# A change to a kernel

A Trainium2 kernel in raw Bass. Each change is traced through the code before it is run; then its result is given, and at the end why.

## The inputs

From the reference program:

~~~python
D_MODEL = 1024
BATCH = 1
SEQ = 128
DEPTH = 2
DEC_BATCH = 1
DEC_SEQ = 256
PAST_LEN = 128
GRID_W = 64
HEAD_DIM = 64
DIFF_HEADS = 4
GQA_HEADS = 8
GQA_KV_HEADS = 2
GQA_GROUP = GQA_HEADS // GQA_KV_HEADS
DIFF_WIDTH = DIFF_HEADS * 2 * HEAD_DIM
GQA_WIDTH = GQA_HEADS * HEAD_DIM
KV_WIDTH = GQA_KV_HEADS * HEAD_DIM
MIX_WIDTH = DIFF_WIDTH + GQA_WIDTH
IN_COLS = 3 * DIFF_WIDTH + GQA_WIDTH + 2 * KV_WIDTH
IN_SPLITS = (DIFF_WIDTH, 2 * DIFF_WIDTH, 3 * DIFF_WIDTH,
             3 * DIFF_WIDTH + GQA_WIDTH, 3 * DIFF_WIDTH + GQA_WIDTH + KV_WIDTH)
D_FF = 2816
N_EXPERTS = 8
TOP_K = 2
N_DENSE = (DEPTH + 1) // 2
N_MOE = DEPTH // 2
Q_BLOCK = 128
ROPE_THETA = 10000.0
EPS = 1e-6
DEEPNORM_ALPHA = (2 * DEPTH) ** 0.25
DEEPNORM_BETA = (8 * DEPTH) ** -0.25
kernel_name = "hybrid_diffusion_diffattn_gqa_moe_step"
~~~

The reference program's inputs, by name, type and shape:

~~~text
x_prompt: float32 [1, 128, 1024]
x_sample: float32 [1, 256, 1024]
cache_a_k: float32 [1, 2, 128, 4, 2, 64]
cache_a_v: float32 [1, 2, 128, 4, 128]
cache_b_k: float32 [1, 2, 128, 2, 64]
cache_b_v: float32 [1, 2, 128, 2, 64]
c: float32 [1, 1024]
c_ctx: float32 [1024]
w_ada: float32 [2, 1024, 6144]
b_ada: float32 [2, 6144]
w_in: float32 [2, 1024, 2304]
w_out: float32 [2, 1024, 1024]
diff_lambda: float32 [2, 4, 64]
diff_subln: float32 [2, 128]
qk_norm_gain: float32 [2, 2, 64]
ln_gain: float32 [2, 2, 1024]
ln_bias: float32 [2, 2, 1024]
w_ffn_gate: float32 [1, 1024, 2816]
w_ffn_up: float32 [1, 1024, 2816]
w_ffn_down: float32 [1, 2816, 1024]
w_router: float32 [1, 1024, 8]
w_moe_gate: float32 [1, 8, 1024, 2816]
w_moe_up: float32 [1, 8, 1024, 2816]
w_moe_down: float32 [1, 8, 2816, 1024]
~~~

## The kernel

This version passes the check below. Parts that the changes do not touch are left out, as marked.

~~~python
import math
from contextlib import ExitStack
import numpy as np
import concourse.bass as bass
from concourse import mybir
F32 = mybir.dt.float32
F32R = mybir.dt.float32r
I32 = mybir.dt.int32
ALU = mybir.AluOpType
ACT = mybir.ActivationFunctionType
AX = mybir.AxisListType.X
P = 128
D = 1024
KD = D // P
DEPTH = 2
NT = 3
# ... lines 17 to 24 left out
FC = 256
# ... lines 26 to 31 left out
TOKENS = NT * P
# ... lines 33 to 42 left out
C_ID, C_UP, C_ONES = 0, 128, 256
# ... lines 44 to 47 left out
C_IOTA = 984
SLOTS = 992
HALF_SLOTS = SLOTS // 2
C_PART = C_IOTA + HALF_SLOTS
# ... lines 52 to 54 left out
C_END = C_ORDER + 3 * 8
SLOTS_PADDED = 1152
FS = 512
NSUPER = 6
HALVES = 33
AHEAD = 16
GRANULES = 33
GU_GRANULES = 22
D_GRANULES = 10
LOADS = 4
# ... lines 65 to 69 left out
T_KIND, T_BASE, T_REST, T_PART, T_ROW, T_EVEN, T_ODD = [TABLE * k for k in range(7)]
ROWS_MAX = 1248
STORES = 48
WIDEST = 320
HI_SLOTS = 7
SUBS = 66
RAWS = 7
RESTS = 22
# ... lines 78 to 84 stand in the diff
    if tail:
        out.append((tail, P * groups, 2 * groups, 0))
    if partner:
        out.append((partner, WIDEST, 2 * groups + (tail > 0), 1))
    return out
def steps_of(blocks, paired):
    out = []
    for n, (at, sc, role) in enumerate(supers_of(paired)):
# ... lines 93 to 95 left out
        halves = [[(n, at, sc, b, h) for b in full] for h in range(2 if sc < NSUPER - 1 else 1)]
        small = [(n, at, sc, b, 0) for b in small]
# ... lines 98 to 100 left out
def is_split(ng):
    return ng in (1, 2)
def subs_of(steps, blocks):
    out, place = [], {}
    last = {step[0:1] + step[4:5]: k for k, step in enumerate(steps) if blocks[step[3]][0] == 0}
    for k in range(1, len(steps) + 1):
        new = []
        for kind, m, count in (("gu", k, 4), ("d", k - 1, 2)):
            if 0 < m < len(steps):
                n, at, sc, b, h = steps[m]
                if blocks[b][0] == 0 and (kind, n, h) not in place:
                    new.append(((last[n, h] + (kind == "d"), kind == "d"), kind, count, n, at, sc, h))
        for _, kind, count, n, at, sc, h in sorted(new):
            place[kind, n, h] = len(out)
            out += [(kind, k, n, at, sc, h, j) for j in range(count)]
# ... lines 116 to 126 left out
def part_view(parts, sub):
    kind, _, _, at, sc, h, j = sub
    if kind == "d":
        pos, r = d_granule(at, sc, 2 * h + j)
    elif sc < NSUPER - 1:
        return parts[(at + j) % GRANULES][2].rearrange("p (q f) -> p q f", q=4)[:, :, FC * h:FC * h + FC]
    else:
        pos, r = at + j // 2, j % 2
    return parts[pos % GRANULES][r].rearrange("p (q f) -> p q f", q=4)
def half_view(buffers, pos, r):
    at = (2 * (pos % GRANULES) + r) % HALVES
    return buffers[:, D * at:D * at + D]
def whole_view(buffers, pos):
    at = 2 * (pos % GRANULES) % HALVES
    return buffers[:, D * at:D * at + 2 * D]
def sub_view(buffers, sub):
    kind, _, _, at, sc, h, j = sub
    if kind == "d":
        pos, r = d_granule(at, sc, 2 * h + j)
        return pos, half_view(buffers, pos, r).rearrange("p (q f) -> p q f", q=4)
    if sc < NSUPER - 1:
        pos = at + j
        return pos, whole_view(buffers, pos).rearrange("p (q f) -> p q f", q=4)[:, :, FC * h:FC * h + FC]
    pos = at + j // 2
# ... lines 151 to 154 left out
def gu_granule(at, sc, kc):
    return (at + kc // 2, kc % 2) if sc < NSUPER - 1 else (at + kc // 4, kc % 4)
# ... lines 157 to 159 left out
    sc, q = divmod(pos, 6)
    kind = "gu" if q < (4 if sc < NSUPER - 1 else 2) else "d"
# ... lines 162 to 165 left out
def tail_tokens(tail):
    return {0: 0, 1: 32, 2: 64}[tail]
# ... lines 168 to 188 left out
    pos = np.arange(2 * P)
# ... lines 190 to 215 left out
def build(nc, x_prompt, x_sample, cache_a_k, cache_a_v, cache_b_k, cache_b_v, c, c_ctx, w_ada,
# ... lines 217 to 220 left out
    with ctx:
# ... lines 222 to 227 left out
        def sem(name):
            return ctx.enter_context(nc.semaphore(name))
# ... lines 230 to 237 left out
        ring = sb_pieces(["ring"], [HALVES * D], F32, False)[0]
# ... lines 239 to 249 left out
        cst, cst_parts = sb_two("cst", [P, C_END])
        x = sb("x", [P, NT, D])
        hT, hT_parts = sb_two("hT", [P, KD, TOKENS])
# ... lines 253 to 292 left out
        where = sb("where", [P, NT, 2])
# ... lines 294 to 296 left out
        base = sb("base", [P, NE])
# ... lines 298 to 318 left out
        proj_in_hi = scratch_parts[:, 5632:8704].rearrange("p (k t) -> p k t", k=KD)
        pT = scratch[:, 7168:8704].rearrange("p (s c k) -> p s c k", s=2, c=2)
        hid_e = cst[:, C_IOTA:C_IOTA + 512].rearrange("p (s f) -> p s f", s=2)
        hidT_e = cst[:, C_COS:C_COS + 512].rearrange("p (s f) -> p s f", s=2)
# ... lines 323 to 327 left out
        o_flat = o[:, :, :].rearrange("p i d -> p (i d)")
        ffn_in_hi = o_parts[:, :, :].rearrange("p i d -> p (i d)").rearrange("p (k t) -> p k t", k=KD)
        ln_par = o_flat[:, 0:2 * D].rearrange("p (a d) -> p a d", a=2)
        mixed = o_flat[:, 2 * D:3 * D]
        early_rows = small[:, 0:D]
        hT_hi = o_parts[:, :, :].rearrange("p i d -> p (i d)")[:, 0:2 * D].rearrange("p (k t) -> p k t", k=KD)
# ... lines 334 to 337 left out
        ln_par_end = [half_view(ring, 17, 0), half_view(ring, 17, 1)]
        mixed_end = hT[:, :, :].rearrange("p k t -> p (k t)")[:, 0:D]
        turned = small[:, 0:4 * NE * NE].rearrange("p (n a e) -> p n a e", n=4, a=NE)
        compared = small[:, 4 * NE * NE:6 * NE * NE].rearrange("p (n a e) -> p n a e", n=2, a=NE)
        in_turn = small[:, 6 * NE * NE:7 * NE * NE].rearrange("p (a e) -> p a e", a=NE)
        before = small[:, 7 * NE * NE:8 * NE * NE].rearrange("p (a e) -> p a e", a=NE)
        rope_a = o_flat[:, 0:512]
        rope_b = o_flat[:, 512:1024]
# ... lines 346 to 351 stand in the diff
        h_table = nc.dram_tensor("h_table", (SLOTS_PADDED, D), F32, kind="Internal").ap()
        x_kept = nc.dram_tensor("x_kept", (P, NT * D), F32, kind="Internal").ap()
        y_rows = nc.dram_tensor("y_rows", (ROWS_MAX + 4 * P, D), F32, kind="Internal").ap()
        ps = ctx.enter_context(nc.psum_tensor("ps", [P, 8, 512], F32))
        ident = cst[:, C_ID:C_ID + P]
# ... lines 357 to 372 left out
        xT_mm = sem("xT_mm")
# ... lines 374 to 395 left out
        gu_mm = sem("gu_mm")
# ... lines 397 to 414 left out
        chosen_ready = sem("chosen_ready")
        prefix_mm = sem("prefix_mm")
        sched_ready = sem("sched_ready")
# ... lines 418 to 423 stand in the diff
        x_back = sem("x_back")
        rows_landed = sem("rows_landed")
        base_turned = sem("base_turned")
        base_act = sem("base_act")
        base_dve = sem("base_dve")
# ... lines 429 to 431 left out
        ring_landed = [sem(f"ring_landed{k}") for k in range(GRANULES)]
        gu_freed = sem("gu_freed")
# ... lines 434 to 445 left out
        rows_cleared = sem("rows_cleared")
# ... lines 447 to 455 left out
        def ada_piece(l, j):
            src = w_ada[l].rearrange("(p k) n -> p k n", k=KD)[:, :, 512 * j:512 * j + 512]
# ... lines 458 to 501 left out
        def ffn_part(q):
            ch, part = divmod(q, 3)
# ... lines 504 to 512 left out
        def expert_loop(eng, at_top, run):
# ... lines 514 to 520 left out
            with nc.body(f"{name}_top", valid_engines=on):
                t = nc.snap(count, min_val=0, max_val=NE - 1)
                variant = eng.value_load(sched[0:1, bass.ds(t + T_KIND, 1)], min_val=0, max_val=last)
                def hint(lo, hi):
# ... lines 525 to 528 left out
                    with eng.If(variant < mid + 1):
                        hint(lo, mid)
                    with eng.If(variant > mid):
                        hint(mid + 1, hi)
                hint(0, last)
                at_top(t, variant)
                tested = list(range(len(SINGLES), last + 1)) + list(range(len(SINGLES)))
                for k in tested[:-1]:
                    eng.br_eq(variant, k, on_true=f"{name}_size{k}", on_false=f"{name}_not{k}").branch_hint(ahead[k])
                    nc.switch_bb(f"{name}_not{k}")
                eng.br(f"{name}_size{tested[-1]}").branch_hint(ahead[tested[-1]])
            for k, (ng, tail, partner) in enumerate(VARIANTS):
                with nc.body(f"{name}_size{k}", valid_engines=on):
                    back = eng.mark_branch_hint_location()
                    top = NE - 2 if partner else NE - 1
                    run(nc.snap(count, min_val=0, max_val=top), ng, tail, partner)
# ... lines 545 to 551 left out
        def _(sp):
# ... lines 553 to 556 left out
            for k, ((kind, src, w), release) in enumerate(gu_plan):
# ... lines 558 to 565 left out
                else:
                    load_chunk(slot, w_ffn_gate[0], w_ffn_up[0], src)
                    for ch in ([] if src == 0 else [src - 1] if src < NCH - 1 else [src - 1, src]):
                        if ch == 0:
                            sp.wait_ge(out_mm, 6)
                        if ch >= D_SLOTS:
                            sp.wait_ge(chunk_done, ch - D_SLOTS + 1)
                        sp.dma_start(down_view(ch % D_SLOTS), down_src(w_ffn_down[0], ch)).then_inc(
# ... lines 574 to 580 stand in the diff
                    for a, src in enumerate((w_moe_gate[0, e], w_moe_up[0, e])):
                        sp.dma_start(whole_view(ring, pos).rearrange("p (k a f) -> p k a f", k=nk, a=2)[:, :, a, :],
                                     src.rearrange("(k p) f -> p k f", p=P)[:, nk * q:nk * q + nk, FS * sc:FS * sc + w]
                                     ).then_inc(landed, 16)
                else:
                    for f in range(2):
                        r0 = FS * sc + FC * q + P * f
                        sp.dma_start(half_view(ring, pos, f), w_moe_down[0, e][r0:r0 + P, :]).then_inc(landed, 16)
            def freed(t, pos):
                kind, _, _, k = granule_of(pos)
                if kind == "gu":
                    sp.wait_ge(gu_freed, t * GU_GRANULES + (k + 1))
                elif pos == GRANULES - 1:
# ... lines 594 to 596 left out
            def experts_of(t):
                return [sp.value_load(sched[0:1, bass.ds(t + at, 1)], min_val=0, max_val=NE - 1)
                        for at in (T_EVEN, T_ODD)]
# ... lines 600 to 608 left out
            with nc.Fori(0, NE - 1, engines=[sp.engine], hint_back_edge=True) as t:
                now = experts_of(t)
                for pos in range(AHEAD, GRANULES):
# ... lines 612 to 614 left out
                for pos in range(AHEAD):
                    freed(t, pos + GRANULES - AHEAD)
                    load_granule(then, pos)
            now = experts_of(NE - 1)
            for pos in range(AHEAD, GRANULES):
# ... lines 620 to 627 left out
        def _(pool):
# ... lines 629 to 653 left out
            pool.dma_start(cond_raw[:, 0, :], c_ctx.rearrange("(p k) -> p k", k=KD)).then_inc(cond_loaded, 16)
            pool.dma_start(cond_raw[:, 1, :], c[0].rearrange("(p k) -> p k", k=KD)).then_inc(cond_loaded, 16)
            pool.wait_ge(pads_cleared, 2)
            pool.dma_start(bada[0:12, :], b_ada[0].rearrange("(j n) -> j n", n=512)).then_inc(bada_loaded, 16)
            pool.dma_start(cst[:, :], consts).then_inc(first_loaded, 16)
# ... lines 659 to 661 left out
            for l in range(DEPTH):
# ... lines 663 to 667 left out
                pool.wait_ge(qkv_copied, 15 * l + 15)
                pool.dma_start(new_a_k[0, l].rearrange("t h c d -> t (h c d)"), qkv[:, 0, AK:AV]).then_inc(stored, 16)
                pool.dma_start(new_a_v[0, l].rearrange("t h d -> t (h d)"), qkv[:, 0, AV:BQ]).then_inc(stored, 16)
# ... lines 671 to 686 stand in the diff
                pool.wait_ge(x_ready, 6 * l + 3)
                if l == 0:
                    pool.wait_ge(ada_mm, 12)
                    pool.dma_start(bada[0:12, :], b_ada[1].rearrange("(j n) -> j n", n=512)).then_inc(bada_loaded, 16)
# ... lines 691 to 696 stand in the diff
            pool.wait_ge(slots_ready, 1)
            for i, n in ((2, 4), (0, 6), (1, 6)):
                pool.wait_ge(hTok_copied, n)
                for a in range(2):
                    pool.indirect_dma_start(h_table[:, :], bass.IndirectOffsetOnAxis(ap=slot_at[:, i, a:a + 1], axis=0),
                                            h_rows[:, i, :], None).then_inc(rows_scattered, 16)
# ... lines 703 to 707 left out
            for i in range(NT):
                if i:
                    pool.wait_ge(folded, 2 * i)
                pool.indirect_dma_start(early_rows, None, y_rows[0:ROWS_MAX, :],
                                        bass.IndirectOffsetOnAxis(ap=row_at[:, 0, i:i + 1], axis=0)
                                        ).then_inc(early_landed[i], 16)
            pool.wait_ge(gu_freed, (NE - 1) * GU_GRANULES + granule_of(18)[3] + 1)
# ... lines 715 to 717 left out
            for i in range(NT):
                pool.indirect_dma_start(late_rows[:, i, :], None, y_rows[0:ROWS_MAX, :],
                                        bass.IndirectOffsetOnAxis(ap=row_at[:, 1, i:i + 1], axis=0)
# ... lines 721 to 734 left out
        def _(act):
# ... lines 736 to 760 left out
            def split_ffn_weight(q):
                ch, part = divmod(q, 3)
                value, _, hi = ffn_part(q)
                if part < 2:
                    k = dense_gu + ch
                    act.wait_ge(gu_landed[gu_slot[k]], gu_value[k])
                    if ch >= 2:
                        act.wait_ge(gu_mm, NT * (ch - 1))
# ... lines 769 to 773 left out
            def copy_columns(j):
                act.wait_ge(ada_expanded, 16 + j + 1)
                act.activation(mod[:, j // 2, 4 * (j % 2):4 * (j % 2) + 4, :],
                               ps[:, piece_bank(1, j), 0:8].rearrange("p (k a) -> p k a", a=2), ACT.Identity,
                               bias=cst[:, C_ONES:C_ONES + 1] if j >= 2 else 0.0).then_inc(ada_exp_copied, 1)
            def modulate_tile(l, i):
# ... lines 780 to 789 left out
                act.activation(hi[:, :, P * i:P * i + P], hT[:, :, P * i:P * i + P], ACT.Copy).then_inc(input_hi, 1)
            def modulate(l, which):
                h = l
                hi = None if which else proj_in_hi
                for kc in range(KD):
                    if kc % 2:
                        if hi is not None:
                            act.wait_ge(hT_dve, 4 * h + kc // 2 + 1)
                            act.activation(hi[:, kc, :], hT[:, kc, :], ACT.Copy).then_inc(input_hi, 1)
                        continue
                    act.wait_ge(xT_mm, 8 * h + kc + 1)
# ... lines 801 to 807 left out
                    if hi is not None:
                        act.wait_ge(hT_act, 4 * h + kc // 2 + 1)
                        act.activation(hi[:, kc, :], hT[:, kc, :], ACT.Copy).then_inc(input_hi, 1)
# ... lines 811 to 865 left out
            def silu(s, k, w):
                act.wait_ge(gu_mm, s + 1)
# ... lines 868 to 939 left out
            for n, k in enumerate(HALF_ORDER):
                act.wait_ge(hTok_mm, n + 1)
                act.activation(h_rows[:, k // 2, 512 * (k % 2):512 * (k % 2) + 512], ps[:, 1 + k, :],
                               ACT.Copy).then_inc(hTok_copied, 1)
# ... lines 944 to 964 stand in the diff
            def expert(t, ng, tail, partner):
                turns = 2 if partner else 1
                s0 = t * STEPS + DENSE
                blocks = blocks_of(ng, tail, partner)
# ... lines 969 to 972 left out
                def silu_step(k):
                    _, _, sc, b, _ = steps[k]
                    rows, f = step_shape(sc, blocks[b][0])
                    act.wait_ge(gu_mm, s0 + (k + 1))
# ... lines 977 to 985 left out
                in_parts = split_steps(steps, blocks) if is_split(ng) else []
                subs = subs_of(steps, blocks)[0] if is_split(ng) else []
                seen = set()
                def split_high(i):
                    pos, raw = sub_view(ring, subs[i])
                    if pos not in seen:
                        seen.add(pos)
                        act.wait_ge(ring_landed[pos % GRANULES], t * 32 + 32 * (pos // GRANULES + 1))
# ... lines 994 to 1003 left out
                if turns > (ng > 0):
                    act.wait_ge(sched_ready, 1).then_inc(hT_hi_ready, turns - (ng > 0))
                for i in subs_before(1):
                    split_high(i)
                for k in range(1 if ng else 0, len(steps) + 1):
                    if k:
                        copy_turned(k - 1)
                    if k < len(steps):
                        ahead = subs_before(k + 1)
                        early = ahead[:2] if len(ahead) > 2 else []
                        for i in early:
                            split_high(i)
# ... lines 1016 to 1026 stand in the diff
                if partner:
                    act.wait_ge(base_turned, t + 2).then_inc(base_act, 1)
                    base_columns(t + turns + 1)
                else:
                    with act.If(t < NE - 1):
                        base_columns(t + turns + 1)
                if partner:
                    act.wait_ge(rest_turned, t + 2).then_inc(rest_act, 1)
                if ng == 0:
                    act.wait_ge(rest_turned, t + 1).then_inc(rest_act, 1)
                rows = [act.value_load(sched[0:1, bass.ds(t + (T_ROW + role), 1)], min_val=0, max_val=ROWS_MAX)
# ... lines 1038 to 1055 left out
                for b, (kind, _, _, role) in enumerate(blocks):
                    tall = {0: P, 1: 32, 2: 64}[kind]
                    row = rows[role] + (0 if role else P * b)
                    act.dma_start(y_rows[bass.ds(row, tall), :], y_sb[0:tall, b, :]).then_inc(rows_out, 16)
# ... lines 1060 to 1062 left out
            def first_silu(t, variant):
                with act.If(variant > 1):
                    act.wait_ge(rest_turned, t + 1)
                    for q in range(2):
                        ins = act.activation(hT[:, 0:4, P + P * q:2 * P + P * q],
                                             ps[:, 2 * q, :].rearrange("p (k t) -> p k t", k=4), ACT.Copy)
                    ins.then_inc(rest_act, 1)
                    act.wait_ge(base_act, t + 1)
                    act.wait_ge(base_dve, t + 1)
                    act.wait_ge(rest_act, t + 1)
                    act.wait_ge(rest_dve, t + 1)
                    act.activation(hT_hi, hT[:, :, 0:2 * P], ACT.Copy).then_inc(hT_hi_ready, 1)
                    act.wait_ge(gu_mm, t * STEPS + (DENSE + 1))
# ... lines 1076 to 1082 left out
        def _(dve):
            chain = [0]
            n_rstd = [0]
            def link(ins):
                chain[0] += 1
                ins.then_inc(dve_step, 1)
                dve.wait_ge(dve_step, chain[0])
# ... lines 1090 to 1115 left out
            def tile_rest(l, i):
                part = (slice(None), slice(None), slice(P * i, P * i + P))
                input_rest(hT_parts[part], hT[part], (proj_in_hi if l else ffn_in_hi)[part])
            def modulate(l, which):
# ... lines 1120 to 1122 left out
                for kc in range(1, KD, 2):
                    dve.wait_ge(xT_mm, 8 * h + kc + 1)
# ... lines 1125 to 1190 left out
            def combine(l, v):
# ... lines 1192 to 1196 left out
                if pr < 4:
# ... lines 1198 to 1201 left out
                    p1, p0 = prob[:, v % 2, 1, 0:nk], prob[:, v % 2, 0, 0:nk]
# ... lines 1203 to 1287 left out
            for l in range(DEPTH):
# ... lines 1289 to 1332 left out
                for i in range(NT):
                    for hf in range(2):
                        part = (slice(None), slice(4 * hf, 4 * hf + 4), slice(P * i, P * i + P))
# ... lines 1336 to 1368 left out
            dve.tensor_tensor(expo[:, :, :], logit[:, :, :], top[:, :].unsqueeze(2).broadcast_to([P, NT, NE]),
# ... lines 1370 to 1372 left out
            for i in range(NT):
                other = logit[:, i, :].unsqueeze(1).broadcast_to([P, NE, NE])
                own = logit[:, i, :].unsqueeze(2).broadcast_to([P, NE, NE])
                dve.tensor_tensor(pr3[:, i], other, own, ALU.is_gt)
                ins = dve.tensor_tensor(pr4[:, i], other, own, ALU.is_equal)
            link(ins)
            low = cst[:, C_LOW:C_LOW + 64]
            link(dve.tensor_tensor(pair2[:, :].rearrange("p (i q) -> p i q", i=NT),
                                   pair2[:, :].rearrange("p (i q) -> p i q", i=NT),
                                   low.unsqueeze(1).broadcast_to([P, NT, 64]), ALU.mult))
# ... lines 1383 to 1391 left out
            link(dve.tensor_tensor(gates[:, :, :], gates[:, :, :], gsum[:, :].unsqueeze(2).broadcast_to([P, NT, NE]),
                                   ALU.mult))
            def base_columns(n):
                dve.wait_ge(base_turned, n)
                dve.tensor_copy(hT[:, 4:8, 0:P], ps[:, 7, :].rearrange("p (k t) -> p k t", k=4)).then_inc(base_dve, 1)
            dve.wait_ge(prefix_mm, 1)
            levels = pairs[:, 0, 0:88].rearrange("p (e n) -> p e n", e=NE)
            link(dve.tensor_tensor(levels, ps[:, 0, 64:64 + NE].unsqueeze(2).broadcast_to([P, NE, 11]),
                                   cst[:, C_LEVEL:C_LEVEL + 11].unsqueeze(1).broadcast_to([P, NE, 11]), ALU.is_gt))
# ... lines 1401 to 1403 left out
            link(dve.tensor_tensor(low3, size[:, :].unsqueeze(1).broadcast_to([P, NE, NE]),
                                   low.rearrange("p (e f) -> p e f", e=NE), ALU.mult))
            link(dve.tensor_reduce(base[:, :], low3, AX, ALU.add))
            link(dve.tensor_scalar(base[:, :], base[:, :], 32.0, None, ALU.mult))
            link(dve.scalar_tensor_tensor(out=slot_of[:, :, :], in0=ps[:, 0, 32:32 + NT * NE].rearrange("p (i e) -> p i e", i=NT),
                                          scalar=1.0, in1=base[:, :].unsqueeze(1).broadcast_to([P, NT, NE]),
                                          op0=ALU.add, op1=ALU.add))
            link(dve.tensor_tensor(slot_of[:, :, :], slot_of[:, :, :], chosen[:, :, :], ALU.mult))
            dve.tensor_reduce(where[:, :, 0:1].rearrange("p i a -> p (i a)"), slot_of[:, :, :], AX, ALU.add)
            link(dve.tensor_reduce(where[:, :, 1:2].rearrange("p i a -> p (i a)"), slot_of[:, :, :], AX, ALU.max))
# ... lines 1414 to 1419 stand in the diff
            link(dve.tensor_scalar(groups[:, :], size[:, :], 2.5, None, ALU.is_gt))
            for g in range(2, 4):
                link(dve.scalar_tensor_tensor(out=groups[:, :], in0=size[:, :], scalar=4 * g - 1.5, in1=groups[:, :],
# ... lines 1423 to 1431 left out
            dve.tensor_copy(stacked[:, 0, :], base[:, :])
# ... lines 1433 to 1441 left out
            link(dve.tensor_tensor(compared, wanted[:, :, :].unsqueeze(2).broadcast_to([P, 2, NE, NE]),
                                   low.rearrange("p (e f) -> p e f", e=NE).unsqueeze(1).broadcast_to([P, 2, NE, NE]),
# ... lines 1444 to 1448 left out
            rest, rest_turn = alone[:, 0, :], alone[:, 1, :]
            link(dve.tensor_tensor(rest, some, large, ALU.subtract))
            dve.tensor_scalar(counted[:, 3:4], counted[:, 2:3], 2.0, 1.0, ALU.mult, ALU.add)
            link(dve.tensor_tensor(rest, rest, little, ALU.subtract))
            dve.tensor_scalar(ahead_of[:, :, :], ahead_of[:, :, :], 2.0, 1.0, ALU.mult, ALU.add)
            link(dve.tensor_tensor(in_turn, rest.unsqueeze(1).broadcast_to([P, NE, NE]),
# ... lines 1455 to 1458 left out
            link(dve.scalar_tensor_tensor(out=rest_turn, in0=rest_turn, scalar=counted[:, 3:4], in1=rest, op0=ALU.add,
# ... lines 1460 to 1462 left out
            dve.tensor_tensor(in_turn, rest_turn.unsqueeze(1).broadcast_to([P, NE, NE]),
                              order_of.unsqueeze(2).broadcast_to([P, NE, NE]), ALU.is_equal)
            link(dve.tensor_tensor(before, rest_turn.unsqueeze(1).broadcast_to([P, NE, NE]),
                                   rest_turn.unsqueeze(2).broadcast_to([P, NE, NE]), ALU.is_lt))
# ... lines 1467 to 1519 left out
            def expert(t, ng, tail, partner):
# ... lines 1521 to 1529 left out
                def split_low(i):
# ... lines 1531 to 1533 left out
                    if (kind, n) not in waited:
                        waited.add((kind, n))
                        if kind == "gu" and n in raw_gate_up:
                            dve.wait_ge(gu_mm, s0 + (raw_gate_up[n] + 1))
# ... lines 1538 to 1551 left out
                if subs:
                    dve.wait_ge(hT_hi_ready, t + 1)
                    dve.wait_ge(gu_mm, s0 + 1)
# ... lines 1555 to 1583 left out
                if partner:
                    dve.wait_ge(base_turned, t + 2).then_inc(base_dve, 1)
# ... lines 1586 to 1654 left out
        def _(pe):
# ... lines 1656 to 1701 left out
            def turn_x(l, which):
# ... lines 1703 to 1706 left out
                for kc in range(KD):
# ... lines 1708 to 1711 left out
                    ins.then_inc(xT_mm, 1)
# ... lines 1713 to 1718 left out
                if routed:
                    logits(KD - 1).then_inc(logit_mm, 1)
# ... lines 1721 to 1817 left out
            def gate_up(s, half):
# ... lines 1819 to 1827 left out
                if half:
                    ins.then_inc(gu_mm, 1)
# ... lines 1830 to 1953 left out
            def turn_back(k):
                i, hf = divmod(k, 2)
                for m in range(4):
                    ins = pe.transpose(ps[:, 1 + k, P * m:P * m + P], hT[:, 4 * hf + m, P * i:P * i + P], ident)
# ... lines 1958 to 1961 left out
            for i in range(NT):
                for b in range(i):
                    pe.matmul(ps[:, 0, 32 + NE * i:32 + NE * i + NE], cst[:, C_ONES:C_ONES + P], chosen[:, b, :],
                              start=(b == 0), stop=False)
                pe.matmul(ps[:, 0, 32 + NE * i:32 + NE * i + NE], cst[:, C_UP:C_UP + P], chosen[:, i, :],
                          start=(i == 0), stop=True)
            for i in range(NT):
                ins = pe.matmul(ps[:, 0, 64:64 + NE], cst[:, C_ONES:C_ONES + P], chosen[:, i, :],
# ... lines 1970 to 1972 left out
                turn_back(k)
            def turn_rows(i, banks):
                for kc in range(KD):
# ... lines 1976 to 1983 stand in the diff
                s0 = t * STEPS + DENSE
                blocks = blocks_of(ng, tail, partner)
                steps = steps_of(blocks, partner > 0)
                starts, ends = ends_of(steps, blocks)
                seen = set()
                in_parts = split_steps(steps, blocks) if is_split(ng) else []
                subs, sub_at = subs_of(steps, blocks) if is_split(ng) else ([], {})
# ... lines 1991 to 1995 left out
                def high_and_low(i, r):
                    c = slice(512 * r, 512 * r + 512)
                    low = part_view(ring_parts, subs[i])[:, 2 * r:2 * r + 2, :]
                    return hi_slots[i % HI_SLOTS][:, c].rearrange("p (a f) -> p a f", a=2), low
                def last_in_parts(k):
                    return blocks[steps[k][3]][1] == P * (ng - 1)
                def gate_up_in_parts(k, half):
                    n, _, sc, b, h = steps[k]
                    col = blocks[b][1]
                    nk = 2 if sc < NSUPER - 1 else 4
                    bank = ps[:, 6 + k % 2, :].rearrange("p (a f) -> p a f", a=2)
                    for kc in range(4 * half, 4 * half + 4):
# ... lines 2008 to 2016 left out
                        ins = pe.matmul(bank, t_hi, w_lo, start=False, stop=(kc == KD - 1))
                        if ends_super(k) and kc % nk == nk - 1 and kc < KD - 1:
                            ins.then_inc(gu_freed, 1)
                    if half:
                        ins.then_inc(gu_mm, counted_to(k))
                def down_in_parts(k):
# ... lines 2023 to 2026 left out
                    for j in range(2):
# ... lines 2028 to 2031 left out
                        for c in range(2):
# ... lines 2033 to 2036 left out
                            if frees and j == 0 and c == 0:
                                ins.then_inc(gu_freed, 1)
# ... lines 2039 to 2048 left out
                def landed(pos):
                    if pos not in seen:
                        seen.add(pos)
                        pe.wait_ge(ring_landed[pos % GRANULES], t * 32 + 32 * (pos // GRANULES + 1))
# ... lines 2053 to 2060 left out
                def gate_up_of(k, half):
                    _, at, sc, b, h = steps[k]
# ... lines 2063 to 2068 left out
                    for kc in range(4 * half, 4 * half + 4):
                        pos, r = gu_granule(at, sc, kc)
                        landed(pos)
                        wt = half_view(ring, pos, 2 * r // nk).rearrange("p (k a f) -> p k a f", k=nk // 2, a=2)[:, r % (nk // 2), :, :]
# ... lines 2073 to 2090 left out
                        if frees_first and kc == 0:
                            first.then_inc(gu_freed, 1)
                        if last_user and r == nk - 1 and not sp_:
                            ins.then_inc(gu_freed, 1)
                    if half:
                        ins.then_inc(gu_mm, counted_to(k))
# ... lines 2097 to 2103 left out
                def down_of(k):
                    n_super, at, sc, b, h = steps[k]
# ... lines 2106 to 2110 left out
                    for f in fs:
                        pos, r = d_granule(at, sc, f)
                        landed(pos)
                        wt = half_view(ring, pos, r)
                        st, sp_ = k in starts and f == fs[0], k in ends and f == fs[-1]
                        if kind == 0:
                            for n in range(2):
                                ins = pe.matmul(ps[:, bank + n, :], hidT_e[:, k % 2, P * (f - fs[0]):P * (f - fs[0]) + P],
                                                wt[:, 512 * n:512 * n + 512], start=st, stop=sp_)
                                if frees and f == fs[0] and n == 0:
                                    ins.then_inc(gu_freed, 1)
                        elif kind == 2:
                            c = P * (f % 2) + 64 * (f // 2) if w == FS else 64 * f
                            for n in range(2):
                                ins = pe.matmul(ps[64 * n:64 * n + 64, bank, :], hidT_e[:, k % 2, c:c + 64],
                                                wt[:, 512 * n:512 * n + 512], start=st, stop=sp_)
                                if frees and f == fs[0] and n == 0:
                                    ins.then_inc(gu_freed, 1)
                        else:
                            for n in range(4):
                                ins = pe.matmul(ps[32 * n:32 * n + 32, bank, 0:256], hidT_e[:, k % 2, 32 * f:32 * f + 32],
                                                wt[:, 256 * n:256 * n + 256], start=st, stop=sp_)
                                if frees and f == fs[0] and n == 0:
                                    ins.then_inc(gu_freed, 1)
                        if r == 1 and sc < NSUPER - 1 and ends_granule(k, f // 2):
                            ins.then_inc(d_freed, 1)
                    if sc == NSUPER - 1 and n_super < len(supers_of(partner > 0)) - 1 and ends_granule(k, 0):
                        ins.then_inc(y_mm, HELD)
                    if in_parts and n_super in raw_downs and blocks[b][3] == 0 and (k or ng > 1):
# ... lines 2140 to 2145 left out
                def turn_next(n):
                    pe.wait_ge(rows_landed, (n + 1) * (16 * LOADS))
                    turn_rows(0, (6, 7)).then_inc(base_turned, 1)
                if ng == 0:
                    pe.wait_ge(base_act, t + 1)
                    pe.wait_ge(base_dve, t + 1)
                    pe.wait_ge(base_dve, t + 1).then_inc(rest_turned, 1)
# ... lines 2153 to 2156 left out
                for k in range(len(steps) + 1):
                    if k == 1:
                        if ng:
                            pe.wait_ge(rest_act, t + 1)
# ... lines 2161 to 2167 stand in the diff
                        gate_up_in_parts(k, 0)
                    elif k < len(steps):
                        gate_up_of(k, 0)
# ... lines 2171 to 2176 left out
                    if k:
# ... lines 2178 to 2180 left out
                        if k == len(steps):
# ... lines 2182 to 2184 left out
                            if partner:
                                pe.wait_ge(hidT_copied, s0 + turns * STEPS).then_inc(base_turned, 1)
                                pe.wait_ge(hidT_copied, s0 + turns * STEPS).then_inc(rest_turned, 1)
                                turn_next(t + turns)
                            else:
                                with pe.If(t < NE - 1):
                                    turn_next(t + turns)
                        if k - 1 in in_parts:
# ... lines 2193 to 2202 stand in the diff
                    pe.wait_ge(base_dve, t + 1)
                    for kc in range(KD):
                        pos, r = gu_granule(0, 0, kc)
                        if r == 0:
                            pe.wait_ge(ring_landed[pos], t * 32 + 32)
                        wt = half_view(ring, pos, r).rearrange("p (a f) -> p a f", a=2)
# ... lines 2209 to 2214 stand in the diff
_INS = ["x_prompt", "x_sample", "cache_a_k", "cache_a_v", "cache_b_k", "cache_b_v", "c", "c_ctx", "w_ada",
        "b_ada", "w_in", "w_out", "diff_lambda", "diff_subln", "qk_norm_gain", "ln_gain", "ln_bias",
        "w_ffn_gate", "w_ffn_up", "w_ffn_down", "w_router", "w_moe_gate", "w_moe_up", "w_moe_down"]
# ... lines 2218 to 2228 left out
        args.append(nc.dram_tensor(name, a.shape, mybir.dt.from_np(a.dtype), kind="ExternalInput").ap())
# ... lines 2230 to 2234 left out
~~~

## The check

Each version is built for the chip and then run in the instruction-level simulator with its race detector on. The run must end, and the outputs must be finite and agree with the reference within bounds. A version can fail by a data race, a semaphore race, a deadlock, NaN or inf, wrong values, a read of memory that it has not written, or a refusal by the build. The simulator fills memory that was never written with NaN and refuses most reads of bytes that still belong to an earlier tile.

## Change 1, to the kernel above

~~~diff
--- before.py
+++ after.py
@@ -78,7 +78,7 @@
 def supers_of(paired):
     if not paired:
         return [(6 * sc, sc, 0) for sc in range(NSUPER)]
-    return [(GRANULES * turn + 6 * sc, sc, (turn + sc) % 2 if sc < NSUPER - 1 else turn)
+    return [(GRANULES * turn + 6 * sc, sc, (turn + sc) % 2)
             for turn in range(2) for sc in range(NSUPER)]
 def blocks_of(groups, tail, partner):
     out = [(0, P * g, 2 * g, 0) for g in range(groups)]
@@ -346,6 +346,7 @@
         ffn_w_hi = [qkv_flat_parts[:, 0:6144], scratch_parts[:, 0:6144]]
         hi_slots = ([o_parts[:, 2, :], ada_rows_parts[:, :], squares_parts[:, :]]
                     + [qkv_flat_parts[:, 4096 + D * j:4096 + D * j + D] for j in range(4)])
+        first_pick = o_flat[:, 0:NT * P].rearrange("p (i t) -> p i t", i=NT)
         h_rows = qkv_flat[:, 4096:4096 + NT * D].rearrange("p (i d) -> p i d", i=NT)
         y_sb = qkv_flat[:, 4096:4096 + HELD * D].rearrange("p (b d) -> p b d", b=HELD)
         late_rows = y_sb
@@ -418,6 +419,7 @@
         hTok_mm = sem("hTok_mm")
         hTok_copied = sem("hTok_copied")
         slots_ready = sem("slots_ready")
+        pick_ready = sem("pick_ready")
         table_cleared = sem("table_cleared")
         rows_scattered = sem("rows_scattered")
         x_stored = sem("x_stored")
@@ -574,7 +576,7 @@
                             d_landed[ch % D_SLOTS], 16)
             def load_granule(experts, pos):
                 kind, sc, q, _ = granule_of(pos)
-                e = experts[sc % 2 if sc < NSUPER - 1 else 0]
+                e = experts[sc % 2]
                 landed = ring_landed[pos]
                 if kind == "gu":
                     nk, w = (2, FS) if sc < NSUPER - 1 else (4, FC)
@@ -671,16 +673,6 @@
                 pool.dma_start(new_b_k[0, l].rearrange("t h d -> t (h d)"), qkv[:, 0, BK:BV]).then_inc(stored, 16)
                 pool.dma_start(new_b_v[0, l].rearrange("t h d -> t (h d)"), qkv[:, 0, BV:COLS]).then_inc(stored, 16)
                 rstds(3, 4)
-                if l == 1:
-                    for r0 in range(0, SLOTS_PADDED, P):
-                        pool.dma_start(h_table[r0:r0 + P, :].rearrange("r (c f) -> r c f", f=P),
-                                       cst[:, C_ONES:C_ONES + P].unsqueeze(1).broadcast_to([P, KD, P])
-                                       ).then_inc(table_cleared, 16)
-                    for r0 in range(0, ROWS_MAX, P):
-                        tall = min(P, ROWS_MAX - r0)
-                        pool.dma_start(y_rows[r0:r0 + tall, :].rearrange("r (c f) -> r c f", f=P),
-                                       cst[0:tall, C_ONES:C_ONES + P].unsqueeze(1).broadcast_to([tall, KD, P])
-                                       ).then_inc(rows_cleared, 16)
                 pool.wait_ge(oT_mm, 6 * l + 6)
                 load_ln(l, 0)
                 rstds(3, 1)
@@ -691,6 +683,15 @@
                     pool.wait_ge(ada_expanded, 16)
                     load_ln(0, 1)
                     load_params(1)
+                    for r0 in range(0, SLOTS_PADDED, P):
+                        pool.dma_start(h_table[r0:r0 + P, :].rearrange("r (c f) -> r c f", f=P),
+                                       cst[:, C_ONES:C_ONES + P].unsqueeze(1).broadcast_to([P, KD, P])
+                                       ).then_inc(table_cleared, 16)
+                    for r0 in range(0, ROWS_MAX, P):
+                        tall = min(P, ROWS_MAX - r0)
+                        pool.dma_start(y_rows[r0:r0 + tall, :].rearrange("r (c f) -> r c f", f=P),
+                                       cst[0:tall, C_ONES:C_ONES + P].unsqueeze(1).broadcast_to([tall, KD, P])
+                                       ).then_inc(rows_cleared, 16)
                     rstds(3, 1)
             pool.dma_start(x_kept, x[:, :, :].rearrange("p i d -> p (i d)")).then_inc(x_stored, 16)
             pool.wait_ge(table_cleared, 16 * (SLOTS_PADDED // P))
@@ -944,21 +945,25 @@
                 if n == 1:
                     act.wait_ge(top_ready, 1)
                     act.activation(expo[:, :, :], expo[:, :, :], ACT.Exp).then_inc(expo_ready, 1)
-            def load_rows(at):
-                for where_at, tall, p0, i in zip(at, (P, P, 64, 64), (0, 0, 0, 64), (0, 1, 2, 2)):
-                    act.dma_start(x[p0:p0 + tall, i, :], h_table[where_at, :]).then_inc(rows_landed, 16)
+            def load_row_block(at, tall, p0, i):
+                act.dma_start(x[p0:p0 + tall, i, :], h_table[at, :]).then_inc(rows_landed, 16)
             def next_rows(t):
                 base, rest, part = [act.value_load(sched[0:1, bass.ds(t + at, 1)], min_val=0, max_val=SLOTS_PADDED - w)
                                     for at, w in ((T_BASE, P), (T_REST, WIDEST - P), (T_PART, TOKENS - WIDEST))]
-                load_rows([bass.ds(base, P), bass.ds(rest, P), bass.ds(rest + P, 64), bass.ds(part, 64)])
+                load_row_block(bass.ds(base, P), P, 0, 0)
+                load_row_block(bass.ds(rest, P), P, 0, 1)
+                load_row_block(bass.ds(rest + P, 64), 64, 0, 2)
+                load_row_block(bass.ds(part, 64), 64, 64, 2)
             def base_columns(n):
                 act.wait_ge(base_turned, n)
                 act.activation(hT[:, 0:4, 0:P], ps[:, 6, :].rearrange("p (k t) -> p k t", k=4), ACT.Copy).then_inc(base_act, 1)
+            base_columns(1)
             act.wait_ge(rows_scattered, 16 * 2 * NT)
             act.wait_ge(x_stored, 16)
-            act.wait_ge(xT_mm, 16)
-            load_rows([slice(0, P), slice(P, 2 * P), slice(2 * P, WIDEST), slice(WIDEST, TOKENS)])
-            base_columns(1)
+            act.wait_ge(xT_mm, 16).then_inc(rows_landed, 16)
+            load_row_block(slice(P, 2 * P), P, 0, 1)
+            load_row_block(slice(2 * P, TOKENS), P, 0, 2)
+            act.wait_ge(xT_mm, 16).then_inc(rows_landed, 16)
             act.wait_ge(rows_cleared, 16 * -(-ROWS_MAX // P))
             act.wait_ge(sched_ready, 1).then_inc(rows_out, STORES)
             act.wait_ge(sched_ready, 1).then_inc(y_act, HELD)
@@ -1016,11 +1021,13 @@
                         silu_step(k)
                         if k == 2 and partner:
                             act.wait_ge(rest_turned, t + 1)
+                            act.wait_ge(rows_landed, t * (16 * LOADS) + 16 * LOADS)
                             act.wait_ge(rest_turned, t + 1).then_inc(rows_landed, 16 * LOADS)
                             next_rows(t + turns)
                         elif k == 2:
                             with act.If(t < NE - 1):
                                 act.wait_ge(rest_turned, t + 1)
+                                act.wait_ge(rows_landed, t * (16 * LOADS) + 16 * LOADS)
                                 next_rows(t + turns)
                         for i in ahead[len(early):]:
                             split_high(i)
@@ -1414,6 +1421,14 @@
             link(dve.tensor_tensor(where[:, :, 0:1], where[:, :, 0:1], where[:, :, 1:2], ALU.subtract))
             link(dve.tensor_scalar(where[:, :, 0:2], where[:, :, 0:2], -1.0, None, ALU.add))
             dve.tensor_copy(slot_at[:, :, :], where[:, :, 0:2]).then_inc(slots_ready, 1)
+            iota = cst[:, C_IOTA:C_IOTA + P]
+            for i in range(NT):
+                ins = dve.tensor_scalar(first_pick[:, i, :], iota, where[:, i, 0:1], None, ALU.is_equal)
+            link(ins)
+            for i in range(NT):
+                ins = dve.scalar_tensor_tensor(out=first_pick[:, i, :], in0=iota, scalar=where[:, i, 1:2],
+                                               in1=first_pick[:, i, :], op0=ALU.is_equal, op1=ALU.add)
+            ins.then_inc(pick_ready, 1)
             some = cst[:, C_ORDER:C_ORDER + NE]
             order_of = cst[:, C_ORDER + NE:C_ORDER + 2 * NE]
             odd_turn = cst[:, C_ORDER + 2 * NE:C_ORDER + 3 * NE]
@@ -1976,8 +1991,12 @@
                     ins = pe.transpose(ps[:, banks[kc // 4], P * (kc % 4):P * (kc % 4) + P], x[:, i, P * kc:P * kc + P], ident)
                 return ins
             pe.wait_ge(hTok_copied, 6)
-            pe.wait_ge(rows_landed, 16 * LOADS)
-            turn_rows(0, (6, 7)).then_inc(base_turned, 1)
+            pe.wait_ge(pick_ready, 1)
+            for kc in range(KD):
+                for i in range(NT):
+                    ins = pe.matmul(ps[:, 6 + kc // 4, P * (kc % 4):P * (kc % 4) + P], h_rows[:, i, P * kc:P * kc + P],
+                                    first_pick[:, i, :], start=(i == 0), stop=(i == NT - 1))
+            ins.then_inc(base_turned, 1)
             pe.wait_ge(sched_ready, 1)
             def expert(t, ng, tail, partner):
                 turns = 2 if partner else 1
@@ -2161,7 +2180,7 @@
                             pe.wait_ge(rest_dve, t + 1)
                     if in_parts and k == in_parts[0]:
                         pe.wait_ge(hT_lo_ready, t + 1)
-                    if k == 0 and ng:
+                    if k == 0:
                         seen.update(gu_granule(0, 0, kc)[0] for kc in range(KD))
                         continue
                     if k in in_parts:
@@ -2193,10 +2212,25 @@
                             down_in_parts(k - 1)
                         else:
                             down_of(k - 1)
+            def first_step_small(t, kind):
+                for kc in range(KD):
+                    pos, r = gu_granule(0, 0, kc)
+                    if r == 0:
+                        pe.wait_ge(ring_landed[pos], t * 32 + 32)
+                    wt = half_view(ring, pos, r).rearrange("p (a f) -> p a f", a=2)
+                    tall = tail_tokens(kind)
+                    f = FS * tall // P
+                    for j in range(P // tall):
+                        ins = pe.matmul(ps[tall * j:tall * j + tall, 6, 0:2 * f].rearrange("p (a f) -> p a f", a=2),
+                                        hT[:, kc, 0:tall], wt[:, :, f * j:f * j + f], start=(kc == 0), stop=(kc == KD - 1))
+                    if r == 1 and kc < KD - 1:
+                        ins.then_inc(gu_freed, 1)
+                ins.then_inc(gu_mm, 1)
             def first_step(t, variant):
                 with pe.If(variant > 1):
                     pe.wait_ge(y_act, t * HELD + HELD)
                     pe.wait_ge(y_dve, t * HELD + HELD)
+                    pe.wait_ge(rows_landed, t * (16 * LOADS) + 16 * LOADS)
                     turn_rows(1, (0, 1))
                     turn_rows(2, (2, 3)).then_inc(rest_turned, 1)
                     pe.wait_ge(base_act, t + 1)
@@ -2209,6 +2243,14 @@
                         ins = pe.matmul(ps[:, 6, :].rearrange("p (a f) -> p a f", a=2), hT[:, kc, 0:P], wt[:, :, 0:FC],
                                         start=(kc == 0), stop=(kc == KD - 1))
                     ins.then_inc(gu_mm, 1)
+                with pe.If(variant < 1):
+                    pe.wait_ge(base_act, t + 1)
+                    pe.wait_ge(base_dve, t + 1)
+                    first_step_small(t, 1)
+                with pe.If(variant == 1):
+                    pe.wait_ge(base_act, t + 1)
+                    pe.wait_ge(base_dve, t + 1)
+                    first_step_small(t, 2)
             expert_loop(pe, first_step, expert)
 QT_AFTER = [range(0, 0), range(0, 2), range(2, 5), range(5, 11), range(11, 14)]
 EXPAND_OF = {4: [4, 5], 5: [6, 7], 6: [8], 7: [9], 8: [10], 9: [11], 10: [], 11: []}
~~~

### Trace

1. The hunks in order.
 - `supers_of`: role of the last super (sc = 5) becomes `(turn + sc) % 2`.
 - `first_pick`: view of `o_flat[:, 0:384]`.
 - `pick_ready`: new semaphore.
 - `load_granule`: expert is `experts[sc % 2]` for sc = 5 too.
 - Pool: DMAs filling `h_table` and `y_rows` move from layer 1 to layer 0.
 - ACT prologue: loads only x tiles 1 and 2, adds two plain `rows_landed` increments, and runs `base_columns(1)` first.
 - ACT expert: new `rows_landed` waits before `next_rows`.
 - DVE: builds `first_pick` from `where` and iota.
 - PE: first base columns come from matmuls into banks 6 and 7.
 - PE expert: step 0 is always skipped; `first_step_small` does it for variants 0 and 1 in bank 6; `first_step` waits for `rows_landed`.

2. Do roles and loaded weights still agree? For a pair, sc 0 gives role 0 in turn 0 and role 1 in turn 1, both loaded from `T_EVEN`. sc 1 gives roles 1 and 0 from `T_ODD`. Formerly sc 5 had roles 0 and 1 with `experts[0]`, matching `T_EVEN`. Now it has (0+5)%2 = 1 and (1+5)%2 = 0 with `experts[1]`, the same mapping as sc 1 and 3. In a single turn both entries must name one expert, since the passing code already mixes them across sc 0 to 4. Weights agree.

3. Do counts survive? Role 0 used supers n = 0, 2, 4, 5, 7, 9; now it uses 0, 2, 4, 7, 9, 11. That is still six, with one being sc 5, so subs per full block are unchanged in number. Starts and ends come from `ends_of(steps, blocks)`. The exact raw/high-slot layout sits in left-out lines and cannot be checked against `RAWS` and `RESTS`. Left open, with no printed line failing.

4. Moved clears. The source is `cst[:, C_ONES:C_ONES + P]`, a constant at this point. Nothing printed reads or writes `h_table` or `y_rows` in layer 0. Scatter still follows `pool.wait_ge(table_cleared, 16 * (SLOTS_PADDED // P))`, 9 DMAs and 144. ACT still waits for `rows_cleared` at 16 * 10. Closed.

5. Is `first_pick` written over live data? `o_flat[:, 0:384]` is also `ln_par`, `rope_a` and part of `hT_hi`. At layer 1 the `ln_par` data serves the normalisation before hT; DVE is past logits, prefix counts and `where` by now, which descend from that normalisation. The end parameters use `ln_par_end` in the ring. `hT_hi` is written in `first_silu` after `rest_turned`, which PE raises after the pick matmuls; the Trainium skill's TensorE page says matmuls complete in program order. Closed as printed.

6. DVE operands: `where[:, i, 0:1]` is a [P, 1] pointer scalar, finished by the linked subtraction of 1. The three `is_equal` writes end in `link(ins)`; then three in-place adds end in `pick_ready`. The iota cells are aliased by `hid_e`, but expert writes there follow `gu_mm` of matmuls issued after the PE wait for `pick_ready`. All operands start at partition 0. Closed.

7. Values. Output kc is sum over tokens of `h_rows[token, 128kc+m] * first_pick[token, slot]`, hence hT[m, kc, slot]. Each slot below 128 matches at most one token, by its low or high slot. With kc = 0: bank 6 columns 0 to 127; kc = 3: 384 to 511; kc = 7: bank 7, 384 to 511. Three matmuls per group run consecutively, so a later start clears only bits of closed groups. Padding slots give 0 where the table gave ones, finite and unselected. Both operands are F32 views, and 0/1 selection keeps the value. The layout equals the transpose.

8. Banks 6 and 7: `turn_back(5)` wrote bank 1 + 5 = 6, read by ACT; `pe.wait_ge(hTok_copied, 6)` closes it. Bank 7 was last read by ACT's second-gate copies, which ACT issued before its `hTok_copied` increments. Closed.

9. Removed ordering: `base_turned` no longer implies that scatter has finished reading `h_rows`. ACT may copy hT columns early, which is harmless because hT is not the scatter source. ACT then waits for `rows_scattered` at 96 before any high split or silu. DVE's `y_sb` copies need down matmuls, which need ACT hidden output, after that wait. PE's own reads of `h_rows` precede `base_turned`, which ACT awaited before rewriting those slots. Closed by that chain.

10. `rows_landed`: prologue 16 + 16 + 16 + 16 = 64. At t = 0, variant above 1, PE waits for 64 and turns tiles 1 and 2. After next rows it is 128, and `turn_next(1)` waits for 128. A pair at t waits for 64(t+1), adds 64, loads 64, reaching 64(t+3), as `turn_next(t + 2)` asks. At t = 7 a single loads nothing. For small variants tile loads might still be flying when overwritten; `act.wait_ge(rows_landed, t * (16 * LOADS) + 16 * LOADS)` closes that. No deadlock: base columns need pick and h copies, neither needing ACT's later waits.

11. Is x tile 0 missing at t = 0? It is no longer read there; the next load writes it before `turn_next` reads. Tile 2 receives rows 256 to 383, the same bytes as its former 64 + 64.

12. Small first step. Kind 1: tall 32, f 128, four outputs at partitions 0, 32, 64, 96, width 256. Kind 2: tall 64, f 256, two outputs of width 512. Each group has its own quadrants, so interleaved starts do not clash. Weight slices 0 to 511 are covered. `hT` awaits `base_act` and `base_dve` t+1, the readers of bank 6.

13. Freed counts: kc = 1, 3, 5 give 3 increments; the fourth granule belongs to the next step's `frees_first`, as `last_user and r == nk - 1 and not sp_` left it before. `gu_mm` rises by 1 and silu asks for s0 + 1. The run then marks positions 0 to 3 seen and skips step 0, so nothing is doubled. `frees_first`'s definition is left out.

14. Could `pe.If(variant == 1)` be refused? Printed code uses `<` and `>` and `br_eq`; equality on a snapped value is not shown. This is unknown builder behaviour and cannot carry a failure.

15. The riskiest new access is the PE read of `h_rows` with `first_pick` into bank 6, closed by `hTok_copied` 6 and `pick_ready` 1; overwriting rows is closed by the new `rows_landed` wait. Residual risk lies in the unseen split layout under the changed super order. The forecast is a pass.

Verdict before the run: it passes the check (chance of passing: 75 in 100).

### Result

The version passed the check. It also gave the right result on a Trainium2 chip.

## Why change 1 passed

A near version failed with a data race:

~~~text
RaceCondition: Single-core race (core 0)
WRITE(x) without proper synchronization with prior op WRITE(x) that updates rows_landed to 32, but this WRITE only waited on rows_landed >= 0. Both are SDMA packets (numbered per (queue, engine) ring, over the whole run, in the order their producers registered them): prior is packets on HWDGE queue of Activation (qActDynamicHW) engines 0,1,2,3,4,5,6,7,8,9,10,11,12,13,14,15 (#0 on engine 0); current is packets on HWDGE queue of Activation (qActDynamicHW) engines 0,1,2,3,4,5,6,7,8,9,10,11,12,13,14,15 (#3 on engine 0): same ring (engine 0), but no packet from #0 up to (not including) #3 carries D [cut]
[cut]
~~~

From that version to this one:

~~~diff
--- before.py
+++ after.py
@@ -1022,4 +1022,5 @@
                         if k == 2 and partner:
                             act.wait_ge(rest_turned, t + 1)
+                            act.wait_ge(rows_landed, t * (16 * LOADS) + 16 * LOADS)
                             act.wait_ge(rest_turned, t + 1).then_inc(rows_landed, 16 * LOADS)
                             next_rows(t + turns)
@@ -1027,4 +1028,5 @@
                             with act.If(t < NE - 1):
                                 act.wait_ge(rest_turned, t + 1)
+                                act.wait_ge(rows_landed, t * (16 * LOADS) + 16 * LOADS)
                                 next_rows(t + turns)
                         for i in ahead[len(early):]:
~~~

The easiest place to break is the reload of `x` during expert 0. Before the change, PE ran `pe.wait_ge(rows_landed, 16 * LOADS)` before the first turn, so `base_turned`, and everything after it, implied that the prologue loads had landed. The change builds the first base columns from `h_rows` and `first_pick`, so that wait is gone.

For a variant above 1, `first_step` waits for `rows_landed` 64 before `rest_turned`. With `ng == 0`, the printed path to `rest_turned` waits on `base_act`, `base_dve` and `ring_landed`, but not on `rows_landed`. ACT can then reach `next_rows` at t = 0 while the prologue DMAs into tiles 1 and 2 are in flight. The DMA skill page says same-queue DMAs are not ordered and only the full semaphore count shows that data landed.

The near version lacked only the two lines `act.wait_ge(rows_landed, t * (16 * LOADS) + 16 * LOADS)`. Its message names two ACT-queue writes of `x`, the prior one taking `rows_landed` to 32. That fits 16 from the plain increment plus 16 from the tile 1 load. The later write is likely the tile 1 load in `next_rows`. At t = 0 the added wait asks for 64: both loads and both plain increments. For later t, `turn_next` has already waited for 64(t + 1) before `base_turned`.

The trace in hindsight. The forecast was right. Step 10 decided it: it counted the prologue to 64 and named the small variants as the place where loads could still fly, closed by the added wait. One clause is wrong: step 12 calls both `base_act` and `base_dve` readers of bank 6, but DVE's `base_columns` reads `ps[:, 7, :]`, so only ACT reads bank 6. Its conclusion still holds, since both waits are made.

Steps 3 and 13 rested in part on left-out lines (`ends_of`, the slot layout, `frees_first`), and step 8 on unseen second-gate copies. Step 14 left builder behaviour open. The result settles that `pe.If(variant == 1)` builds and that the new super order agrees with the split layout in the cases run.

To carry over. When a change replaces the reads that waited for a set of loads, check on every variant that the next overwrite of the same buffer still waits for the loads' full count. DMAs on one queue do not order each other's writes.
